# A change to a kernel

A Trainium2 kernel in raw Bass. Each change is traced through the code before it is run; then its result is given, and at the end why.

## The inputs

From the reference program:

~~~python
D_MODEL = 1024
BATCH = 1
SEQ = 256
DEPTH = 2
D_FF = 2816
NORM_EPS = 1e-6
NSA_HEADS = 8
NSA_KV_HEADS = 2
NSA_GROUP = NSA_HEADS // NSA_KV_HEADS
NSA_HEAD_DIM = 64
CMP_BLOCK = 32
CMP_STRIDE = 16
SEL_BLOCK = 64
SEL_TOPK = 16
WINDOW = 512
Q_BLOCK = 128
ROPE_THETA = 10000.0
FORCE_SCORE = 1e4
SSD_HEADS = 16
SSD_HEAD_DIM = 64
SSD_D_INNER = SSD_HEADS * SSD_HEAD_DIM
SSD_GROUPS = 2
SSD_STATE = 128
SSD_CONV = 4
SSD_CHUNK = 128
SSD_NORM_EPS = 1e-5
RWKV_HEAD_DIM = 64
RWKV_HEADS = D_MODEL // RWKV_HEAD_DIM
DECAY_LORA = 64
AAA_LORA = 64
GATE_LORA = 160
RWKV_GN_EPS = 64e-5
N_EVEN = (DEPTH + 1) // 2
N_ODD = DEPTH // 2
NSA_Q_W = NSA_HEADS * NSA_HEAD_DIM
NSA_KV_W = NSA_KV_HEADS * NSA_HEAD_DIM
SSD_XBC = SSD_D_INNER + 2 * SSD_GROUPS * SSD_STATE
IN_SPLITS = (NSA_Q_W, NSA_KV_W, NSA_KV_W, NSA_KV_W, NSA_KV_W, NSA_KV_W, NSA_KV_W,
             NSA_HEADS * 3, SSD_D_INNER, SSD_XBC, SSD_HEADS)
IN_WIDTH = sum(IN_SPLITS)
MIX_OUT_WIDTH = NSA_Q_W + SSD_D_INNER
def setup_inputs(seed=0):
    out = dict(first_inputs(seed))
    for name, value in second_inputs(seed + 1).items():
        if name != "x":
            out[name + "_2"] = value
    return out
def setup_inputs(seed=0):
    import zlib
    import numpy as np
    out = dict(_drawn_inputs(seed))
    spreads = {}
    factors = {'a_cmp_pe_k': 64.0,
     'a_cmp_pe_v': 8.0,
     'c_w1': 8.0,
     'c_w2': 8.0,
     'c_ln_b': 4.487,
     'gdn_norm_w_2': 64.0,
     'moe_group_b_2': 25.653,
     'moe_expert_b_2': 30.569}
    for name, (base, spread) in spreads.items():
        noise = np.random.default_rng([zlib.crc32(name.encode()), seed]).standard_normal(out[name].shape)
        drawn = base * np.exp(spread * noise) if base else spread * noise
        out[name] = __import__('jax').numpy.asarray(drawn.astype(out[name].dtype))
    for name, factor in factors.items():
        out[name] = (out[name] * factor).astype(out[name].dtype)
    return out
~~~

## The kernel

This version passes the check below. Parts that the changes do not touch are left out, as marked.

~~~python
from contextlib import ExitStack
import numpy as np
import concourse.bass as bass
import concourse.mybir as mybir
from concourse.alu_op_type import AluOpType as ALU
F32 = mybir.dt.float32
F32R = mybir.dt.float32r
ACT = mybir.ActivationFunctionType
AX = mybir.AxisListType.X
P = 128
D = 1024
T = 256
C = D // P
# ... lines 14 to 19 left out
FB = 256
# ... lines 21 to 28 left out
        self.at, self.parts, self.n, self.first = {}, [], 0, 0
# ... lines 30 to 33 left out
        self.at[name] = (self.n, a.shape[1])
# ... lines 35 to 47 left out
def shape_constants(pk, gains):
# ... lines 49 to 65 left out
    inv = (10000.0 ** (-np.arange(0, 64, 2, dtype=np.float32) / np.float32(64))).astype(np.float32)
# ... lines 67 to 86 left out
def lay_out(a):
# ... lines 88 to 90 left out
    def by_columns(w):
        for n in range(0, w.shape[1], FB):
            slots.append(columns_slot(w[:, n:n + FB]))
# ... lines 94 to 101 left out
    for layer in range(2):
# ... lines 103 to 131 left out
            pk.features("d_skip", np.repeat(a["b_d_skip"][0], 64))
            pk.features("ssd_norm", a["b_norm_w"][0])
# ... lines 134 to 145 stand in the diff
            lora = np.zeros((P, 2, D), np.float32)
            lora[:, 0], lora[:32, 1] = a["c_g2"][0][:P], a["c_g2"][0][P:]
            slots.append(lora.reshape(P, SLOT))
            by_rows(a["c_w_o"][0])
            for n in ("w0", "a0", "k_k", "k_a", "r_k", "ln_g", "ln_b"):
# ... lines 151 to 187 left out
        self.engine, self.stage, self.real = None, "", False
# ... lines 189 to 210 left out
    def up(self, name, *key):
        if not self.real:
            assert self.engine_of.setdefault(name, self.engine) == self.engine, name
            self.used_in.setdefault(name, set()).add(self.stage)
            self.raised.append((name, key))
            return None, 1
        return self.sems[name], 1
    def ge(self, name, *key):
        if not self.real:
            return None, 0
        return self.sems[name], self.values[name, key]
# ... lines 222 to 237 left out
    def take(self, e, key, *used_up, of=(4, 5, 6, 7)):
        b = of[self.turn % len(of)]
        self.turn += 1
        for signal in self.until.get(b, ()):
            e.wait_ge(*self.k.ge(*signal))
        self.until[b] = used_up
        self.place[key] = b
        return self.k.bank[b]
    def at(self, *key):
        return self.k.bank[self.place.get(key, 0)]
class Weights:
# ... lines 249 to 265 left out
    def take(self):
        self.to_use += 1
        return self.to_use - 1
# ... lines 269 to 272 left out
    def done(self, i, *signals):
        loc, mem, _ = self.where[i]
        self.load(loc, mem, *signals)
class Kernel:
    def __init__(self, nc, x_in, w_in, pack_in, out, n_slots, at, first):
# ... lines 278 to 282 left out
        self.up, self.ge = self.signals.up, self.signals.ge
# ... lines 284 to 286 left out
        sb = lambda n, s, t=F32: c.enter_context(nc.sbuf_tensor(n, s, t))
        self.ring = sb("weight_ring", [P, RING, SLOT])
# ... lines 289 to 292 left out
        self.unused = sb("unused_result", [P, 1])
        self.y_sums, self.y_part, self.y_dev, self.y_inv = (sb(m, [P, n]) for m, n in (("y_square_sums", 4), ("out_part", 2), ("out_deviation", 2), ("out_inverse", 2)))
# ... lines 295 to 301 stand in the diff
        self.weights = Weights(self, n_slots)
        for i in range(RING):
            self.weights.load(i, self.ring[:, i, :])
        self.stages = []
    def par(self, name, lo=0, n=None, rows=P):
        o, w = self.params_at[name]
        return self.pk[0:rows, o + lo:o + (w if n is None else lo + n)]
# ... lines 309 to 359 left out
        run("PE", self.tensor_program)
# ... lines 361 to 373 left out
        on = {"PE": block.tensor, "DVE": block.vector, "ACT": block.scalar, "POOL": block.gpsimd, "SP": block.sync}
# ... lines 375 to 379 left out
def halves(ps, m=2):
    return ps[:, :].rearrange("p (m t) -> p m t", m=m)
def column_half(w, n):
# ... lines 383 to 385 left out
class Stage:
# ... lines 387 to 393 left out
    def sb(self, name, shape, dtype=F32, stack=None):
        return (stack or self.mem).enter_context(self.k.nc.sbuf_tensor(f"{name}_{self.n}", shape, dtype))
    def begun(self):
        return (self.k.stages[self.n - 1].y_key(3),) if self.n else ()
    def begin(self, e):
        for signal in self.begun():
            e.wait_ge(*self.k.ge(*signal))
        if self.n == 1:
            e.wait_ge(self.k.params_in, 16)
# ... lines 403 to 408 left out
    def early_act(self, e):
        self.begin(e)
    def early_dve(self, e):
        self.begin(e)
    def early_pool(self, e):
        self.begin(e)
# ... lines 415 to 423 left out
        ps = k.banks.take(e, (self.n, key), ("deviation", self.n, key))
# ... lines 425 to 465 left out
    def back_act(self, e, scale=1.0):
# ... lines 467 to 483 left out
    def back_dve(self, e, gain, scale=1.0):
# ... lines 485 to 509 left out
    def product_buffers(self, stack, chunks=C, depth=3):
        self.x_r = self.sb(f"source_hi_lo{len(self.units)}", [P, 2, chunks, T], F32R, stack)
        self.w_r = self.sb(f"weight_hi_lo{len(self.units)}", [P, depth, 2, D], F32R, stack)
        self.depth, self.unit0 = depth, len(self.units)
    def plan_units(self, n_slots, half, on_pool=0):
        k = self.k
        for _ in range(n_slots):
            i = k.weights.take()
            for n in range(2):
                u = len(self.units)
                self.units.append((i, half(k.weights.mem(i), n), self.w_r[:, (u - self.unit0) % self.depth], u - self.depth if u - self.depth >= self.unit0 else None))
                if u - self.unit0 < on_pool:
                    self.on_pool.add(u)
            k.weights.done(i, self.lo_key(u))
# ... lines 524 to 527 left out
    def split_act(self, e, u):
        k = self.k
        i, src, w, before = self.units[u]
        e.wait_ge(*k.weights.landed(i))
        if before is not None:
            e.wait_ge(*k.ge("unit", self.n, before))
        e.activation(self.shaped(w[:, 0, :], src), src, ACT.Copy).then_inc(*k.up("weights_hi", self.n, u))
    def split_lo(self, e, u):
        k = self.k
        i, src, w, before = self.units[u]
        e.wait_ge(*k.ge("weights_hi", self.n, u))
        e.tensor_tensor(self.shaped(w[:, 1, :], src), src, self.shaped(w[:, 0, :], src).bitcast(F32), ALU.subtract).then_inc(*k.up(*self.lo_key(u)))
    def split_dve(self, e, u):
        if u not in self.on_pool:
            self.split_lo(e, u)
    def split_pool(self, e, u):
        if u in self.on_pool:
            self.split_lo(e, u)
    def source_act(self, e, tag, src, signals, free=None, bias=None):
        k = self.k
        for c in range(len(signals)):
            if free is not None and c == 0:
                e.wait_ge(*k.ge(*free))
            if signals[c] is not None:
                e.wait_ge(*k.ge(*signals[c]))
            if bias is None:
                e.activation(self.x_r[:, 0, c, :], src[:, c, :], ACT.Copy).then_inc(*k.up("source_hi", self.n, tag, c))
            else:
                e.activation(self.x_r[:, 0, c, :], src[:, c, :], ACT.Identity, bias=bias[:, c:c + 1]).then_inc(*k.up("source_hi", self.n, tag, c))
    def source_lo(self, e, tag, src, c, bias=None):
        k = self.k
        e.wait_ge(*k.ge("source_hi", self.n, tag, c))
        if bias is None:
            e.tensor_tensor(self.x_r[:, 1, c, :], src[:, c, :], self.x_r[:, 0, c, :].bitcast(F32), ALU.subtract).then_inc(*k.up("source_lo", self.n, tag, c))
        else:
            e.scalar_tensor_tensor(out=self.x_r[:, 1, c, :], in0=src[:, c, :], scalar=bias[:, c:c + 1], in1=self.x_r[:, 0, c, :].bitcast(F32),
                                   op0=ALU.add, op1=ALU.subtract).then_inc(*k.up("source_lo", self.n, tag, c))
    def source_dve(self, e, tag, src, chunks=C):
        for c in range(chunks):
            self.source_lo(e, tag, src, c)
# ... lines 568 to 571 left out
    def columns_pe(self, e, u, ps, tag=None):
        k, w = self.k, self.units[u][2]
        e.wait_ge(*k.ge(*self.lo_key(u)))
        for c in range(C):
            if tag is not None:
                e.wait_ge(*k.ge("source_lo", self.n, tag, c))
            cut = slice(c * P, (c + 1) * P)
            mm = self.mm3(e, ps, (w[:, 0, cut], w[:, 1, cut]), (self.x_r[:, 0, c, :], self.x_r[:, 1, c, :]), c == 0, c == C - 1)
        mm.then_inc(*k.up("unit", self.n, u))
    def out_rows_pe(self, e, first, tag, chunks=C):
# ... lines 582 to 594 left out
class Ffn(Stage):
# ... lines 596 to 603 left out
        self.x_r = self.sb("x_hi_lo", [P, 2, C, T], F32R)
# ... lines 605 to 643 left out
    def split_gate_up_act(self, e, j):
        k, n = self.k, self.n
        for m in range(2):
            src, hi, lo = self.gate_up_parts(j, m)
# ... lines 648 to 651 left out
    def split_gate_up_lo(self, e, j):
        k, n = self.k, self.n
        for m in range(2):
            src, hi, lo = self.gate_up_parts(j, m)
            e.wait_ge(*k.ge("weights_hi", n, "gate_up", j, m))
            e.tensor_tensor(lo, src, hi.bitcast(F32), ALU.subtract).then_inc(*k.up(*self.lo_key("gate_up", j, m)))
    def split_down_act(self, e, b, fc):
        k, n = self.k, self.n
        src, hi, lo = self.down_parts(b, fc)
# ... lines 661 to 664 left out
    def split_down_lo(self, e, b, fc):
        k, n = self.k, self.n
        src, hi, lo = self.down_parts(b, fc)
        e.wait_ge(*k.ge("weights_hi", n, "down", b, fc))
        e.tensor_tensor(lo, src, hi.bitcast(F32), ALU.subtract).then_inc(*k.up(*self.lo_key("down", b, fc)))
    def split_act(self, e, split):
        (self.split_gate_up_act if len(split) == 1 else self.split_down_act)(e, *split)
    def split_dve(self, e, split):
        (self.split_gate_up_lo if len(split) == 1 else self.split_down_lo)(e, *split)
    def early_act(self, e):
        self.begin(e)
        self.split_gate_up_act(e, 0)
# ... lines 677 to 735 left out
    def early_pool(self, e):
        self.begin(e)
        self.split_gate_up_lo(e, 0)
# ... lines 739 to 769 left out
        ps = [self.gate_up_bank(e, 0, q) for q in range(TT)]
# ... lines 771 to 788 left out
        ps = k.banks.take(e, (n, "x_sums"), ("x_deviation", n), of=(7,))
# ... lines 790 to 796 left out
        ps = k.banks.take(e, (n, "hidden_T", b), ("hidden_lo", n, b), of=(7,))
# ... lines 798 to 835 left out
class Conv(Stage):
    TAPS = 3
    def setup(self):
        k, K = self.k, self.TAPS
# ... lines 840 to 856 left out
    def early_act(self, e):
        self.begin(e)
        self.split_act(e, 0)
# ... lines 860 to 884 left out
    def dve(self, e):
        k, n, K = self.k, self.n, self.TAPS
# ... lines 887 to 915 left out
    def early_pool(self, e):
        self.begin(e)
        self.split_pool(e, 0)
    def pool(self, e):
        k, n, K = self.k, self.n, self.TAPS
# ... lines 921 to 927 left out
class Moe(Stage):
# ... lines 929 to 932 left out
    def setup(self):
        k, sb = self.k, self.sb
# ... lines 935 to 948 left out
        inner = ExitStack()
# ... lines 950 to 987 left out
        ps = k.banks.take(e, (n, "logits_T"), ("logits_T", n), of=(0,))
# ... lines 989 to 998 left out
        ps = k.banks.take(e, (n, "logits"), ("logits_biased", n), of=(1,))
# ... lines 1000 to 1030 left out
    def router_dve(self, e):
# ... lines 1032 to 1038 left out
        best, psel, m1, m2, g1, g2, top = (s[:, :, j:j + 1] for j in range(7))
        g2 = s[:, :, 5:6]
        tmp, grp, tmp2, els, e1, e2, rest, both = (s[:, :, 8 * j:8 * j + 8] for j in range(1, 9))
        ps = k.banks.at(n, "logits")[:, 0:T].rearrange("p (q f) -> p q f", q=TT)
# ... lines 1043 to 1093 left out
        (i_g, w_g), (i_u, w_u), _ = self.shared_slots[u // 2]
        ps = k.banks.take(e, (n, "shared", u), ("shared_hidden", n, u, 0), of=(4 + u % 3,))
# ... lines 1096 to 1128 left out
        ps = k.banks.take(e, (n, "ranks"), ("over_capacity", n), of=(7,))
# ... lines 1130 to 1137 left out
        ps = k.banks.at(n, "ranks")
# ... lines 1139 to 1183 left out
        ps = k.banks.take(e, (n, "gather", g, m), ("packed_h", n, g, m))
# ... lines 1185 to 1202 left out
        ps = k.banks.take(e, (n, "packed", p), ("packed_hidden", n, p))
# ... lines 1204 to 1228 left out
        ps = k.banks.take(e, (n, "turned", p), ("turned", n, p), ("place_gates", n, p), ("scatter", n, p))
# ... lines 1230 to 1238 left out
        ps = k.banks.at(n, "turned", p)
# ... lines 1240 to 1254 left out
        ps = k.banks.take(e, (n, "down", p, m), ("expert_lo", n, p, m))
# ... lines 1256 to 1462 left out
class Inverse:
# ... lines 1464 to 1466 left out
    def at(self, buf, nt, tag, nt_signal, t_free, nl_free):
        self.buf, self.nt, self.tag, self.nt_signal, self.t_free, self.nl_free = buf, nt, tag, nt_signal, t_free, nl_free
        return self
# ... lines 1470 to 1492 left out
        ps = k.banks.take(e, self.key("xt", l), ("inv_new_tt", *self.key(l)))
# ... lines 1494 to 1516 left out
    def dve(self, e, s):
# ... lines 1518 to 1525 left out
        elif s % 2 == 0:
            l, last = (s + 1) // 2, (s + 1) // 2 == len(self.levels) - 1
            e.wait_ge(*k.ge("inv_products", *self.key(l)))
            if not last:
                if l > 1:
                    e.wait_ge(*k.ge("inv_new_t", *self.key(l - 1)))
                e.tensor_tensor(b["t"][:, :, :], b["t"][:, :, :], heads4(k.banks.at(*self.key("tx", l))), ALU.subtract).then_inc(*k.up("inv_new_t", *self.key(l)))
            if l > 1:
                e.wait_ge(*k.ge("inv_new_tt", *self.key(l - 1)))
            e.tensor_tensor(b["tt"][:, :, :], b["tt"][:, :, :], heads4(k.banks.at(*self.key("xt", l))), ALU.subtract).then_inc(*k.up("inv_new_tt", *self.key(l)))
# ... lines 1536 to 1548 left out
class Modulation:
# ... lines 1550 to 1559 left out
    def fill(self, e, engine, pieces):
        done = self.written.get(engine, 0)
        for p in range(done, min(done + pieces, 2 * self.SLOTS + 1)):
            if engine == "PE":
                self.piece_pe(e, p)
            elif engine == "ACT" and p < 2 * self.SLOTS:
                self.piece_act(e, p)
            elif engine == "DVE" and p in (self.SLOTS, 2 * self.SLOTS):
                self.layer_dve(e, p // self.SLOTS - 1)
        self.written[engine] = min(done + pieces, 2 * self.SLOTS + 1)
# ... lines 1570 to 1590 left out
    def piece_act(self, e, p):
# ... lines 1592 to 1595 left out
        e.activation(k.mod_rows[:, p % 2, :], k.bank[1 + p % 2][:, 0:FB], ACT.Copy).then_inc(*k.up("mod_row", p))
    def layer_dve(self, e, i):
        k, mod, g = self.k, self.k.mod[i], self.k.gain
        part = lambda m: mod[:, m * C:(m + 1) * C]
        e.wait_ge(*k.ge("mod_column", (i + 1) * self.SLOTS - 1))
        e.tensor_tensor(mod[:, :], k.bank[0][:, 0:6 * C], k.par(f"ada_b{i}"), ALU.add).then_inc(*k.up("mod_summed", i))
# ... lines 1602 to 1606 left out
class Rwkv(Stage):
    KAPPA = float(np.exp(-0.5))
    LEVELS = (1, 2, 4, 8, 16, 32)
    def setup(self):
        k, sb, w = self.k, self.sb, self.k.weights
        self.r, self.kk_, self.v, self.sg, self.a = (sb(m, [P, C, T]) for m in ("r", "k", "v", "decay", "a"))
        self.g_hid, self.pend = sb("gate_hidden", [P, 2, T]), sb("chunk_decay", [P, C, 4])
        self.units = []
# ... lines 1615 to 1630 stand in the diff
        inner.close()
# ... lines 1632 to 1637 stand in the diff
        self.W, self.Stmp = isb("W", [P, 4, P]), isb("state_sum", [P, 4, P])
        inner.close()
        self.inverses = [Inverse(self, self.LEVELS, par) for par in range(2)]
        i = w.take()
        self.gate_w = (i, w.mem(i))
        self.out0 = len(self.units)
        self.product_buffers(self.mem)
        self.x_r_out = self.x_r
# ... lines 1646 to 1666 stand in the diff
            ps = k.banks.take(e, (n, tag, m), (empty, n, tag, m))
# ... lines 1668 to 1677 stand in the diff
            e.wait_ge(*k.weights.landed(i))
# ... lines 1679 to 1686 stand in the diff
            if h == 0:
                e.wait_ge(*k.weights.landed(i))
# ... lines 1689 to 1703 stand in the diff
        self.mod.fill(e, "PE", 99)
        self.heads_pe(e, "mean", k.y, ("y", n, 3), "y_less_mean")
        self.heads_pe(e, "var", self.a, ("y_squares", n), "y_var")
# ... lines 1707 to 1713 left out
        e.wait_ge(*k.ge("mod_summed", 1))
        self.out_rows_pe(e, self.out0, "out")
# ... lines 1716 to 1760 stand in the diff
        self.mod.fill(e, "ACT", 99)
        d, sq = self.sg, self.a
        self.use_out_buffers()
        self.split_act(e, self.out0)
        self.split_act(e, self.out0 + 1)
        e.wait_ge(*k.ge("y_less_mean", n, "mean", 3))
        e.activation(al(sq), al(d), ACT.Square).then_inc(*k.up("y_squares", n))
        e.wait_ge(*k.ge("y_var", n, "var", 3))
        e.activation(al(sq), al(sq), ACT.Ln).then_inc(*k.up("y_log", n))
        e.wait_ge(*k.ge("y_log", n))
        e.activation(al(sq), al(sq), ACT.Exp, scale=-0.5).then_inc(*k.up("y_inverse", n))
        self.source_act(e, "out", d, [("gated", n, c) for c in range(C)])
# ... lines 1773 to 1834 stand in the diff
        self.mod.fill(e, "DVE", 99)
        d, sq, y = self.sg, self.a, k.y
        self.use_out_buffers()
        self.split_dve(e, self.out0)
        self.split_dve(e, self.out0 + 1)
        for m in range(4):
            two = slice(2 * m, 2 * m + 2)
            e.wait_ge(*k.ge("head_sums", n, "mean", m))
            e.scalar_tensor_tensor(out=d[:, two, :], in0=halves(k.banks.at(n, "mean", m)), scalar=-1.0 / 64, in1=y[:, two, :], op0=ALU.mult, op1=ALU.add).then_inc(*k.up("y_less_mean", n, "mean", m))
        for m in range(4):
            two = slice(2 * m, 2 * m + 2)
            e.wait_ge(*k.ge("head_sums", n, "var", m))
            e.tensor_scalar(sq[:, two, :], halves(k.banks.at(n, "var", m)), 1.0 / 64, 64e-5, ALU.mult, ALU.add).then_inc(*k.up("y_var", n, "var", m))
        e.wait_ge(*k.ge("y_inverse", n))
        e.tensor_tensor(al(d), al(d), al(sq), ALU.mult).then_inc(*k.up("y_normed", n))
# ... lines 1850 to 1854 left out
            e.tensor_tensor(d[:, c, :], d[:, c, :], k.banks.at(n, "gate", c)[:, 0:T], ALU.mult).then_inc(*k.up("gated", n, c))
        self.source_dve(e, "out", d)
        for u in range(self.out0, self.out0 + 6):
            self.split_dve(e, u + 2)
# ... lines 1859 to 1874 stand in the diff
            for q in range(TT):
                self.block_pool(e, sg, q)
        for c in range(C):
            e.wait_ge(*k.ge("y_affine", n, c))
            e.tensor_tensor(self.sg[:, c, :], self.sg[:, c, :], k.h[:, c, :], ALU.add).then_inc(*k.up("bonus_added", n, c))
# ... lines 1880 to 1882 left out
    MASKED = (("nt", "t", "A", "before64", -1.0), ("nl", "x", "A", "before64", 1.0), ("rb", "t", "R", "upto64", 1.0), ("rk", "x", "R", "upto64", 1.0))
    def it(self, sg, q):
        return 2 * sg + q
# ... lines 1886 to 1888 left out
    def block_pe(self, e, sg, q):
# ... lines 1890 to 1892 left out
        A, R = self.sg, self.r
        if it == 0:
            e.wait_ge(*k.ge("B", n))
            e.wait_ge(*k.ge("R", n))
# ... lines 1897 to 1901 left out
        for par in range(2):
            bf = self.bufs[par]
            for dst, L, Rh, mask, sign in self.MASKED:
# ... lines 1905 to 1909 left out
                mm.then_inc(*k.up("masked_product", n, it, par, dst))
        for par in range(2):
# ... lines 1912 to 1918 left out
        inv = [self.begin_inverse(par, it) for par in range(2)]
# ... lines 1920 to 1923 left out
        for j in (2 * q, 2 * q + 1):
            self.mod.fill(e, "PE", 2)
            s_now = self.S[j % 2]
            if j:
                ps = k.banks.take(e, (n, "AS", it, j), ("W", n, it, j))
                e.wait_ge(*k.ge("state", n, sg, j))
# ... lines 1930 to 1932 left out
            for par in range(2):
# ... lines 1934 to 1938 left out
                e.wait_ge(*k.ge(*inv[par].done()))
# ... lines 1940 to 1951 left out
            if j % 2:
# ... lines 1953 to 1955 left out
                for m in range(4):
# ... lines 1957 to 1962 left out
                    for par in range(2):
                        f = slice(par * 64, par * 64 + 64)
                        e.matmul(o[f], self.U[:, m, f], self.bufs[par]["rb"][:, m, :], start=False, stop=False, skip_group_check=True)
                        mm = e.matmul(o[f], self.tok["V"][:, m, f], self.bufs[par]["rk"][:, m, :], start=False, stop=par == 1, skip_group_check=True)
                mm.then_inc(*k.up("y_product", n, it))
# ... lines 1968 to 1974 stand in the diff
        for par in range(2):
            f = slice(par * 64, par * 64 + 64)
            e.wait_ge(*k.ge("lak_v", n, it, par))
            e.activation(self.lv[:, :, f], heads4(k.banks.at(n, "lv", it, par))[:, :, f], ACT.Copy).then_inc(*k.up("LakV", n, it, par))
        inv = [self.begin_inverse(par, it) for par in range(2)]
        for s in range(inv[0].steps):
            self.mod.fill(e, "ACT", 1)
            for v in inv:
                v.act(e, s)
        for j in (2 * q, 2 * q + 1):
            self.mod.fill(e, "ACT", 2)
            rows = slice((j % 2) * 64, (j % 2) * 64 + 64)
            for par in range(2):
# ... lines 1988 to 1991 left out
                e.activation(self.U_half[j % 2][rows, :, o], heads4(k.banks.at(n, "U", it, j, par))[rows, :, o], ACT.Copy).then_inc(*k.up("U_half", n, it, j, par))
            if j % 2:
                e.wait_ge(*k.ge("y_product", n, it))
                e.activation(k.y[:, 4 * sg:4 * sg + 4, q * P:(q + 1) * P], heads4(k.banks.at(n, "y", it)), ACT.Copy).then_inc(*k.up("y", n, it))
    def block_dve(self, e, sg, q):
        k, n, it = self.k, self.n, self.it(sg, q)
        tq = slice(q * P, (q + 1) * P)
        if it == 0:
            e.wait_ge(*k.ge("B", n))
        else:
            e.wait_ge(*k.ge("y", n, it - 1))
        for par in range(2):
            bf = self.bufs[par]
            for name, src in (("t", self.a), ("x", self.kk_)):
                e.tensor_scalar(bf[name][:, :, :], src[:, 4 * sg:4 * sg + 4, tq], self.rows_of(par), None, ALU.mult).then_inc(*k.up("head_rows", n, it, par, name))
            for dst, L, Rh, mask, sign in self.MASKED:
                e.wait_ge(*k.ge("masked_product", n, it, par, dst))
                e.scalar_tensor_tensor(out=bf[dst][:, :, :], in0=heads4(k.banks.at(n, dst, it, par)), scalar=sign, in1=four(k.par(mask)),
                                       op0=ALU.mult, op1=ALU.mult).then_inc(*k.up("masked", n, it, par, dst))
        inv = [self.begin_inverse(par, it) for par in range(2)]
# ... lines 2012 to 2015 left out
        for j in (2 * q, 2 * q + 1):
# ... lines 2017 to 2022 left out
            if j < 3:
                e.wait_ge(*k.ge("state_products", n, it, j))
                e.tensor_tensor(self.Stmp[:, :, :], heads4(k.banks.at(n, "S", it, j)), four(k.par("half_ones")), ALU.mult).then_inc(*k.up("state_sum", n, it, j, 0))
                e.wait_ge(*k.ge("state_sum", n, it, j, 0))
                if j:
                    e.wait_ge(*k.ge("state", n, sg, j))
# ... lines 2029 to 2032 left out
                e.tensor_tensor(s_next[:, :, :], self.Stmp[:, :, :], self.pend[:, 4 * sg:4 * sg + 4, j:j + 1].to_broadcast([P, 4, P]),
                                ALU.mult).then_inc(*k.up("state", n, sg, j + 1))
    def block_pool(self, e, sg, q):
# ... lines 2036 to 2042 left out
        for i in range(2):
            cols = k.par("cols_half", P * i, P).unsqueeze(1).to_broadcast([P, 4, P])
            e.tensor_tensor(self.R_half[i][:, :, :], self.r[:, 4 * sg:4 * sg + 4, tq], cols, ALU.mult).then_inc(*k.up("R_half", n, it, i))
        inv = [self.begin_inverse(par, it) for par in range(2)]
# ... lines 2047 to 2055 left out
class NsaSsd(Stage):
    TAPS, N_CMP, HEADS, DEEP = 4, 15, 16, 4
    SCALE = 64.0 ** -0.5
    def setup(self):
        k, w, K = self.k, self.k.weights, self.TAPS
# ... lines 2061 to 2071 left out
        self.x_r_in = self.x_r
# ... lines 2073 to 2101 left out
        sb = self.sb
# ... lines 2103 to 2139 left out
        ps = k.banks.take(e, (n, "rotate", u), ("rope_sin", n, u))
        e.wait_ge(*k.ge("qkv", n, u))
        e.matmul(ps[:, 0:T], k.par("turn"), self.roped(u), start=True, stop=True).then_inc(*k.up("rotated", n, u))
    def inputs_act(self, e):
        k, n, K = self.k, self.n, self.TAPS
# ... lines 2145 to 2174 left out
    def inputs_dve(self, e):
        k, n, K = self.k, self.n, self.TAPS
# ... lines 2177 to 2411 left out
        ps = k.banks.take(e, (n, "cumsum"), ("decay_less", n))
# ... lines 2413 to 2422 left out
        ps = k.banks.take(e, (n, "B_tok"), ("B_tok", n))
# ... lines 2424 to 2543 left out
        ps = k.banks.at(n, "cumsum")
# ... lines 2545 to 2577 left out
        self.x_r = self.x_r_in
# ... lines 2579 to 2581 left out
        self.x_r = self.x_r_out
# ... lines 2583 to 2585 left out
    def early_act(self, e):
        self.begin(e)
        self.split_act(e, 0)
# ... lines 2589 to 2592 left out
        self.x_r = self.x_r_in
# ... lines 2594 to 2600 left out
        self.x_r = self.x_r_out
# ... lines 2602 to 2607 left out
        self.x_r = self.x_r_in
# ... lines 2609 to 2614 left out
        self.x_r = self.x_r_out
# ... lines 2616 to 2619 left out
    def early_pool(self, e):
        self.begin(e)
        self.split_pool(e, 0)
# ... lines 2623 to 2627 left out
class Delta(Stage):
    TAPS, H = 4, 8
    LEVELS = (1, 2, 4, 8, 16, 32, 64)
    NAMES = ("nt", "attn", "t", "tt", "x", "nl", "dec", "k_tok", "vb", "kg", "qd", "state")
    def setup(self):
        k, K = self.k, self.TAPS
        sb = self.sb
# ... lines 2635 to 2637 left out
        inner = ExitStack()
        self.raw, self.taps = self.sb("qkv_raw", [P, 2, K - 1 + T], F32, inner), self.sb("qkv_taps", [P, 2, T], F32, inner)
        self.product_buffers(inner)
        self.x_r_in = self.x_r
# ... lines 2642 to 2646 left out
        inner = ExitStack()
# ... lines 2648 to 2666 left out
    def inputs_act(self, e):
        k, n, K = self.k, self.n, self.TAPS
# ... lines 2669 to 2689 left out
    def inputs_dve(self, e):
        k, n, K = self.k, self.n, self.TAPS
# ... lines 2692 to 2709 left out
        ps = k.banks.take(e, (n, "cumsum"), ("decay_less", n))
# ... lines 2711 to 2719 left out
        ps = k.banks.take(e, (n, tag, m), empty)
# ... lines 2721 to 2732 left out
        for x, dst in enumerate((self.q_T, self.k_T)):
# ... lines 2734 to 2756 left out
        ps = k.banks.at(n, "cumsum")
# ... lines 2758 to 2761 left out
        for x, (dst, s2) in enumerate(((self.q_T, float(P)), (self.k_T, 1.0))):
# ... lines 2763 to 2863 left out
        at = lambda m: heads4(k.banks.at(m, *key))
# ... lines 2865 to 2949 left out
        self.x_r = self.x_r_in
# ... lines 2951 to 2956 left out
        self.x_r = self.x_r_out
        self.out_rows_pe(e, self.out0, "out")
        self.back_pe(e)
    def early_act(self, e):
        self.begin(e)
        self.split_act(e, 0)
# ... lines 2963 to 2966 left out
        self.x_r = self.x_r_in
# ... lines 2968 to 2977 left out
        self.x_r = self.x_r_out
# ... lines 2979 to 2985 left out
        self.x_r = self.x_r_in
# ... lines 2987 to 2995 left out
        self.x_r = self.x_r_out
# ... lines 2997 to 3000 left out
    def early_pool(self, e):
        self.begin(e)
        self.split_pool(e, 0)
# ... lines 3004 to 3043 left out
~~~

## The check

Each version is built for the chip and then run in the instruction-level simulator with its race detector on. The run must end, and the outputs must be finite and agree with the reference within bounds. A version can fail by a data race, a semaphore race, a deadlock, NaN or inf, wrong values, a read of memory that it has not written, or a refusal by the build. The simulator fills memory that was never written with NaN and refuses most reads of bytes that still belong to an earlier tile. The race detector takes semaphore waits and drains, with what follows from them, as order. Queue order serves between TensorE's matmuls and transposes, except in the row-tile case below; on another engine it does not order a compute instruction's write after an earlier compute instruction's read, whatever the distance. It also counts as data races, when nothing orders them, two engines on one PSUM bank and 32-partition quadrant, reads included; two matmuls from different row tiles of one tiling mode into one bank and quadrant; and two Pool instructions in which different Q7 cores both read or both write the same 16 partitions, the cores being counted from each operand's start partition. A wait on an engine's compute instruction covers its earlier compute instructions. Most reads of SBUF or PSUM bytes last written under another tensor's name are refused, padding included.

## Change 1, to the kernel above

~~~diff
--- before.py
+++ after.py
@@ -134,12 +134,13 @@
         else:
             for n in range(6):
                 pk.features(f"mu{n}", a["c_mu"][0, n])
+            by_columns(a["c_w_k"][0])
             by_columns(np.concatenate([a["c_w1"][0], a["c_a1"][0]], 1))
             by_columns(a["c_g1"][0])
             lora = np.zeros((P, 2, D), np.float32)
             lora[:64, 0], lora[:64, 1] = a["c_w2"][0], a["c_a2"][0]
             slots.append(lora.reshape(P, SLOT))
-            for n in ("r", "k", "v"):
+            for n in ("r", "v"):
                 by_columns(a[f"c_w_{n}"][0])
             for i in range(2):
                 by_columns(a["ada_w_2"][i])
@@ -295,7 +296,6 @@
         self.flags = sb("overflows", [P, 2], mybir.dt.int32)
         self.cs = sb("silu_c", [P, C])
         self.mod = [sb(f"mod{i}", [P, 6 * C]) for i in range(2)]
-        self.mod_rows = sb("mod_rows", [P, 2, FB])
         self.gain = sb("mod_gain", [P, 2, 4, C])
         self.bank = [c.enter_context(nc.psum_tensor(f"bank{i}", [P, 512], F32)) for i in range(8)]
         self.banks = Banks(self)
@@ -1615,16 +1615,17 @@
         inner = ExitStack()
         isb = lambda m, s: self.sb(m, s, F32, inner)
         self.xx, self.m0, self.m1 = isb("x_shifted", [P, C, T]), isb("mixed0", [P, C, T]), isb("mixed1", [P, C, T])
-        self.hw, self.one_less = isb("lora_hidden", [P, 2, T]), isb("one_less_ka", [P, C])
-        self.product_buffers(inner, depth=2)
+        self.hw, self.one_less = self.m0[:, 0:2, :], isb("one_less_ka", [P, C])
+        self.product_buffers(inner, depth=3)
         self.x_r_in = self.x_r
+        self.plan_units(4, column_half)
         s = [w.take() for _ in range(3)]
         self.lora = [(i, w.mem(i)) for i in s[:2]]
         w.done(s[0], ("lora_hidden", self.n, 1))
         w.done(s[1], ("lora_hidden", self.n, 3))
         self.lora.append((s[2], w.mem(s[2])))
         w.done(s[2], ("lora_out", self.n, 1, C - 1))
-        for _ in range(3):
+        for _ in range(2):
             self.plan_units(4, column_half)
         self.mod = Modulation(k, self.n)
         k.modulation = self.mod
@@ -1632,6 +1633,7 @@
         inner = ExitStack()
         self.tok = {m: isb(f"{m}_tokens", [P, 4, P]) for m in "BKV"}
         self.bufs = [{m: isb(f"{m}{par}", [P, 4, P]) for m in ("nt", "rb", "rk", "t", "tt", "x", "nl")} for par in range(2)]
+        k.mod_rows = isb("mod_rows", [P, 2, FB])
         self.lv, self.S = isb("LakV", [P, 4, P]), [isb(f"state{i}", [P, 4, P]) for i in range(2)]
         self.U = isb("U", [P, 4, P])
         self.U_half, self.V_half, self.R_half = ([isb(f"{m}_half{i}", [P, 4, P]) for i in range(2)] for m in "UVR")
@@ -1646,21 +1648,15 @@
         self.plan_units(1, row_half)
         w.done(i, ("gate_out", self.n, C - 1))
         self.plan_units(3, row_half)
-    MIXES = ((1, 0), (4, 1), (5, 0), (0, 1), (2, 0), (3, 1))
-    def mix_free(self, x):
-        n = self.n
-        return (None, None, ("lora_hidden", n, 0), ("lora_hidden", n, 1), ("lora_hidden", n, 3), ("source_lo", n, 0, C - 1))[x]
-    def mix_dve(self, e, x):
-        k, n = self.k, self.n
-        mu, b = self.MIXES[x]
-        if x == 0:
-            e.wait_ge(*k.ge("x_shifted", n, 1))
-        if self.mix_free(x) is not None:
-            e.wait_ge(*k.ge(*self.mix_free(x)))
-        for c in range(C):
-            e.scalar_tensor_tensor(out=(self.m0, self.m1)[b][:, c, :], in0=self.xx[:, c, :], scalar=k.par(f"mu{mu}")[:, c:c + 1], in1=k.h[:, c, :],
-                                   op0=ALU.mult, op1=ALU.add).then_inc(*k.up("mixed", n, x, c))
-    HIDDEN = ((0, 0, 0, 64, ACT.Tanh), (1, 0, 64, 64, ACT.Copy), (2, 1, 0, 128, ACT.Sigmoid), (2, 1, 128, 32, ACT.Sigmoid))
+    MU = (2, 1, 4, 5, 0, 3)
+    def mixed(self, x):
+        return (self.m0, self.sg, self.a, self.k.y, self.r, self.v)[x]
+    def mix_dve(self, e, x, c):
+        k = self.k
+        e.scalar_tensor_tensor(out=self.mixed(x)[:, c, :], in0=self.xx[:, c, :], scalar=k.par(f"mu{self.MU[x]}")[:, c:c + 1], in1=k.h[:, c, :],
+                               op0=ALU.mult, op1=ALU.add).then_inc(*k.up("mixed", self.n, x, c))
+    SOURCES = (0, 4, 5)
+    HIDDEN = ((1, 0, 0, 64, ACT.Tanh), (2, 0, 64, 64, ACT.Copy), (3, 1, 0, 128, ACT.Sigmoid), (3, 1, 128, 32, ACT.Sigmoid))
     def heads_pe(self, e, tag, src, signal, empty, lhs="half_ones"):
         k, n = self.k, self.n
         for m in range(4):
@@ -1668,10 +1664,17 @@
             if m == 0:
                 e.wait_ge(*k.ge(*signal))
             e.matmul(ps[:, :], k.par(lhs), src[:, 2 * m:2 * m + 2, :], start=True, stop=True).then_inc(*k.up("head_sums", n, tag, m))
+    def unit_pe(self, e, u):
+        k, n = self.k, self.n
+        ps = k.banks.take(e, (n, "unit", u), ("rkv", n, u))
+        self.columns_pe(e, u, ps[:, 0:T], u // 8 if u % 8 == 0 else None)
     def pe(self, e):
         k, n = self.k, self.n
         self.begin(e)
         self.norm_pe(e)
+        self.x_r = self.x_r_in
+        for u in range(8):
+            self.unit_pe(e, u)
         for h, (x, s, lo, m, fn) in enumerate(self.HIDDEN):
             i, w = self.lora[s]
             ps = k.banks.take(e, (n, "hidden", h), ("lora_act", n, h))
@@ -1679,8 +1682,9 @@
             for c in range(C):
                 if h < 3:
                     e.wait_ge(*k.ge("mixed", n, x, c))
-                mm = e.matmul(ps[0:m, 0:T], w[:, c * FB + lo:c * FB + lo + m], (self.m0, self.m1)[self.MIXES[x][1]][:, c, :], start=c == 0, stop=c == C - 1)
+                mm = e.matmul(ps[0:m, 0:T], w[:, c * FB + lo:c * FB + lo + m], self.mixed(x)[:, c, :], start=c == 0, stop=c == C - 1)
             mm.then_inc(*k.up("lora_hidden", n, h))
+        self.heads_pe(e, "kk", self.xx, ("kk_squared", n), "kk_sums")
         i, w = self.lora[2]
         for h in range(2):
             e.wait_ge(*k.ge("lora_act", n, h))
@@ -1689,15 +1693,9 @@
             for c in range(C):
                 ps = k.banks.take(e, (n, "lora", h, c), ("lora_sigmoid", n, h, c))
                 e.matmul(ps[:, 0:T], w[0:64, h * D + c * P:h * D + (c + 1) * P], self.hw[0:64, h, :], start=True, stop=True).then_inc(*k.up("lora_out", n, h, c))
-        self.x_r = self.x_r_in
-        for u in range(24):
-            ps = k.banks.take(e, (n, "unit", u), ("rkv", n, u))
-            self.columns_pe(e, u, ps[:, 0:T], u // 8 if u % 8 == 0 else None)
-        self.mod.fill(e, "PE", 5)
-        self.heads_pe(e, "kk", self.xx, ("kk_squared", n), "kk_sums")
-        self.mod.fill(e, "PE", 5)
-        self.heads_pe(e, "bonus", self.xx, ("rk_scaled", n, C - 1), "bonus")
-        self.mod.fill(e, "PE", 2)
+        for u in range(8, 24):
+            self.unit_pe(e, u)
+        self.heads_pe(e, "bonus", self.m0, ("rk_scaled", n, C - 1), "bonus")
         for sg in range(2):
             for q in range(TT):
                 self.block_pe(e, sg, q)
@@ -1716,45 +1714,62 @@
         self.back_pe(e)
     def use_out_buffers(self):
         self.x_r = self.x_r_out
+    def early_act(self, e):
+        self.begin(e)
+        self.split_act(e, 0)
+    def unit_act(self, e, u):
+        k, n, c = self.k, self.n, u % 8
+        if u + self.depth - 1 < 24:
+            self.split_act(e, u + self.depth - 1)
+        e.wait_ge(*k.ge("unit", n, u))
+        e.activation((self.kk_, self.r, self.v)[u // 8][:, c, :], k.banks.at(n, "unit", u)[:, 0:T], ACT.Copy).then_inc(*k.up("rkv", n, u))
     def act(self, e):
         k, n = self.k, self.n
         al = lambda x: x[:, :, :]
+        kk, inv, gs = self.m1, self.xx, self.sg
         e.activation(k.cs[:, :], k.par("c"), ACT.Silu).then_inc(*k.up("silu_c"))
         self.norm_act(e)
+        self.x_r = self.x_r_in
+        for u in range(1, self.depth - 1):
+            self.split_act(e, u)
+        self.source_act(e, 0, self.mixed(0), [("mixed", n, 0, c) for c in range(C)])
+        for u in range(8):
+            self.unit_act(e, u)
+            e.wait_ge(*k.ge("rkv", n, u))
+            e.activation(kk[:, u, :], self.kk_[:, u, :], ACT.Copy, scale=k.par("k_k")[:, u:u + 1]).then_inc(*k.up("kk_scaled", n, u))
+        e.wait_ge(*k.ge("mixed", n, 5, C - 1))
+        e.wait_ge(*k.ge("kk_scaled", n, C - 1))
+        e.activation(al(inv), al(kk), ACT.Square).then_inc(*k.up("kk_squared", n))
         for h, (x, s, lo, m, fn) in enumerate(self.HIDDEN):
+            if h == 2:
+                self.source_act(e, 1, self.mixed(4), [("mixed", n, 4, c) for c in range(C)], ("unit", n, 7))
             e.wait_ge(*k.ge("lora_hidden", n, h))
             e.activation((self.hw if h < 2 else self.g_hid)[0:m, h % 2, :], k.banks.at(n, "hidden", h)[0:m, 0:T], fn).then_inc(*k.up("lora_act", n, h))
         for h, (dst, bias) in enumerate(((self.sg, "w0"), (self.a, "a0"))):
             for c in range(C):
                 e.wait_ge(*k.ge("lora_out", n, h, c))
                 e.activation(dst[:, c, :], k.banks.at(n, "lora", h, c)[:, 0:T], ACT.Sigmoid, bias=k.par(bias)[:, c:c + 1]).then_inc(*k.up("lora_sigmoid", n, h, c))
-        self.x_r = self.x_r_in
-        for g, dst in enumerate((self.r, self.kk_, self.v)):
-            self.source_act(e, g, (self.m0, self.m1)[self.MIXES[3 + g][1]], [("mixed", n, 3 + g, c) for c in range(C)], ("unit", n, 8 * g - 1) if g else None)
-            if g == 0:
-                self.split_act(e, 0)
-            for c in range(C):
-                u = 8 * g + c
-                if u + 1 < 24:
-                    self.split_act(e, u + 1)
-                e.wait_ge(*k.ge("unit", n, u))
-                e.activation(dst[:, c, :], k.banks.at(n, "unit", u)[:, 0:T], ACT.Copy).then_inc(*k.up("rkv", n, u))
-        gs, kk, t3, t4 = self.m0, self.m1, self.xx, k.y
-        self.mod.fill(e, "ACT", 5)
-        e.wait_ge(*k.ge("sum_before", n))
-        e.activation(al(t4), al(t4), ACT.Exp, scale=-self.KAPPA).then_inc(*k.up("decay_before", n))
-        e.wait_ge(*k.ge("kk_scaled", n, C - 1))
-        e.activation(al(t3), al(kk), ACT.Square).then_inc(*k.up("kk_squared", n))
-        e.wait_ge(*k.ge("kk_sums", n, "kk", 3))
-        e.activation(al(t3), al(t3), ACT.Ln, scale=65536.0).then_inc(*k.up("kk_log", n))
-        e.wait_ge(*k.ge("kk_log", n))
-        e.activation(al(t3), al(t3), ACT.Exp, scale=-0.5).then_inc(*k.up("kk_inverse", n))
-        self.mod.fill(e, "ACT", 5)
-        e.wait_ge(*k.ge("A", n))
-        e.activation(al(t4), al(gs), ACT.Exp, scale=self.KAPPA).then_inc(*k.up("growth", n))
-        e.wait_ge(*k.ge("K", n))
-        e.activation(al(t3), al(gs), ACT.Exp, scale=-self.KAPPA).then_inc(*k.up("decay", n))
-        self.mod.fill(e, "ACT", 2)
+        for u in range(8, 24):
+            if u == 16:
+                self.source_act(e, 2, self.mixed(5), [("mixed", n, 5, c) for c in range(C)], ("unit", n, 15))
+            self.unit_act(e, u)
+            if u == 8:
+                e.wait_ge(*k.ge("kk_sums", n, "kk", 3))
+                e.activation(al(inv), al(inv), ACT.Ln, scale=65536.0).then_inc(*k.up("kk_log", n))
+            elif u == 9:
+                e.wait_ge(*k.ge("kk_log", n))
+                e.activation(al(inv), al(inv), ACT.Exp, scale=-0.5).then_inc(*k.up("kk_inverse", n))
+            elif u == 10:
+                e.wait_ge(*k.ge("log_sums", n, C - 1))
+                e.activation(al(k.h), al(gs), ACT.Exp, scale=self.KAPPA).then_inc(*k.up("growth", n))
+            elif u == 11:
+                e.activation(al(k.y), al(gs), ACT.Exp, scale=-self.KAPPA).then_inc(*k.up("decay", n))
+            elif u in (12, 13):
+                if u == 12:
+                    e.wait_ge(*k.ge("one_less", n))
+                    e.wait_ge(*k.ge("lora_sigmoid", n, 1, C - 1))
+                for c in range(4 * (u - 12), 4 * (u - 12) + 4):
+                    e.activation(self.m0[:, c, :], self.a[:, c, :], ACT.Identity, scale=k.par("k_a")[:, c:c + 1], bias=self.one_less[:, c:c + 1]).then_inc(*k.up("k_factor", n, c))
         for sg in range(2):
             for q in range(TT):
                 self.block_act(e, sg, q)
@@ -1773,62 +1788,80 @@
         for u in range(self.out0, self.out0 + 6):
             self.split_act(e, u + 2)
         self.back_act(e)
+    def unit_dve(self, e, u):
+        if u + self.depth - 1 < 24:
+            self.split_dve(e, u + self.depth - 1)
     def dve(self, e):
         k, n = self.k, self.n
         h, al = k.h, lambda x: x[:, :, :]
+        kk, inv, gs, growth, decay, factor = self.m1, self.xx, self.sg, k.h, k.y, self.m0
+        sg, a, r, v, kx = self.sg, self.a, self.r, self.v, self.kk_
+        chunks = lambda x: x[:, :, :].rearrange("p c t -> p (c t)").rearrange("p (b t) -> p b t", t=64)
+        self.x_r = self.x_r_in
+        self.split_dve(e, 0)
         self.norm_dve(e, k.par("a1_gain2"))
         e.wait_ge(*k.ge("h_scaled", n, C - 1))
         e.tensor_tensor(self.xx[:, :, 1:], h[:, :, 0:T - 1], h[:, :, 1:], ALU.subtract).then_inc(*k.up("x_shifted", n, 0))
         e.tensor_scalar(self.xx[:, :, 0:1], h[:, :, 0:1], -1.0, None, ALU.mult).then_inc(*k.up("x_shifted", n, 1))
-        for x in range(4):
-            self.mix_dve(e, x)
-        self.x_r = self.x_r_in
-        for g in range(3):
-            self.source_dve(e, g, (self.m0, self.m1)[self.MIXES[3 + g][1]])
-            if g == 0:
-                self.split_dve(e, 0)
-            for c in range(C):
-                u = 8 * g + c
-                if u + 1 < 24:
-                    self.split_dve(e, u + 1)
-            if g < 2:
-                self.mix_dve(e, 4 + g)
-        gs, kk, t3, t4 = self.m0, self.m1, self.xx, k.y
-        sg, a, r, v, kx = self.sg, self.a, self.r, self.v, self.kk_
-        self.mod.fill(e, "DVE", 5)
-        e.wait_ge(*k.ge("rkv", n, 23))
-        for c in range(C):
-            e.tensor_tensor_scan(gs[:, c, :], k.par("not_first64"), sg[:, c, :], 0.0, ALU.mult, ALU.add).then_inc(*k.up("log_sums", n, c))
-            e.tensor_scalar(kk[:, c, :], kx[:, c, :], k.par("k_k")[:, c:c + 1], None, ALU.mult).then_inc(*k.up("kk_scaled", n, c))
+        e.wait_ge(*k.ge("x_shifted", n, 1))
+        for c in range(C + 2):
+            if c < C:
+                self.mix_dve(e, 0, c)
+            if c >= 2:
+                self.source_lo(e, 0, self.mixed(0), c - 2)
+        for u in range(1, self.depth - 1):
+            self.split_dve(e, u)
+        e.tensor_scalar(self.one_less[:, :], k.par("k_a"), -1.0, 1.0, ALU.mult, ALU.add).then_inc(*k.up("one_less", n))
+        for u in range(8):
+            self.unit_dve(e, u)
+            for x in range(5 * u, 5 * u + 5):
+                self.mix_dve(e, 1 + x // C, x % C)
+        self.source_dve(e, 1, self.mixed(4))
         for m in range(4):
             e.wait_ge(*k.ge("head_sums", n, "kk", m))
-            e.tensor_scalar(t3[:, 2 * m:2 * m + 2, :], halves(k.banks.at(n, "kk", m)), 1e-24, None, ALU.max).then_inc(*k.up("kk_sums", n, "kk", m))
-        self.mod.fill(e, "DVE", 5)
-        e.wait_ge(*k.ge("kk_inverse", n))
-        e.scalar_tensor_tensor(out=al(kk), in0=al(kk), scalar=256.0, in1=al(t3), op0=ALU.mult, op1=ALU.mult).then_inc(*k.up("kk", n))
-        e.wait_ge(*k.ge("kk", n))
-        e.wait_ge(*k.ge("decay_before", n))
-        e.scalar_tensor_tensor(out=al(sg), in0=al(kk), scalar=-1.0, in1=al(t4), op0=ALU.mult, op1=ALU.mult).then_inc(*k.up("A", n))
-        e.tensor_scalar(self.one_less[:, :], k.par("k_a"), -1.0, 1.0, ALU.mult, ALU.add).then_inc(*k.up("one_less", n))
-        e.wait_ge(*k.ge("one_less", n))
+            e.tensor_scalar(inv[:, 2 * m:2 * m + 2, :], halves(k.banks.at(n, "kk", m)), 1e-24, None, ALU.max).then_inc(*k.up("kk_sums", n, "kk", m))
         for c in range(C):
-            e.tensor_scalar(t3[:, c, :], a[:, c, :], k.par("k_a")[:, c:c + 1], self.one_less[:, c:c + 1], ALU.mult, ALU.add).then_inc(*k.up("k_factor", n, c))
-        e.wait_ge(*k.ge("k_factor", n, C - 1))
-        e.tensor_tensor(al(kx), al(kx), al(t3), ALU.mult).then_inc(*k.up("k_scaled", n))
-        e.wait_ge(*k.ge("k_scaled", n))
-        e.tensor_tensor(al(t3), al(r), al(kx), ALU.mult).then_inc(*k.up("rk", n))
-        e.wait_ge(*k.ge("rk", n))
-        for c in range(C):
-            e.tensor_scalar(t3[:, c, :], t3[:, c, :], k.par("r_k")[:, c:c + 1], None, ALU.mult).then_inc(*k.up("rk_scaled", n, c))
+            e.wait_ge(*k.ge("lora_sigmoid", n, 0, c))
+            e.tensor_tensor_scan(gs[:, c, :], k.par("not_first64"), sg[:, c, :], 0.0, ALU.mult, ALU.add).then_inc(*k.up("log_sums", n, c))
+        for u in range(8, 24):
+            if u == 16:
+                self.source_dve(e, 2, self.mixed(5))
+            self.unit_dve(e, u)
+            if u == 10:
+                e.wait_ge(*k.ge("kk_inverse", n))
+                e.scalar_tensor_tensor(out=al(kk), in0=al(kk), scalar=256.0, in1=al(inv), op0=ALU.mult, op1=ALU.mult).then_inc(*k.up("kk", n))
+            elif u == 12:
+                e.wait_ge(*k.ge("kk", n))
+                e.wait_ge(*k.ge("decay", n))
+                e.scalar_tensor_tensor(out=chunks(sg)[:, :, 1:], in0=chunks(kk)[:, :, 1:], scalar=-1.0, in1=chunks(decay)[:, :, 0:63], op0=ALU.mult, op1=ALU.mult).then_inc(*k.up("A", n, 0))
+                e.tensor_scalar(chunks(sg)[:, :, 0:1], chunks(kk)[:, :, 0:1], -1.0, None, ALU.mult).then_inc(*k.up("A", n, 1))
+            elif u == 13:
+                e.wait_ge(*k.ge("k_factor", n, C - 1))
+                e.tensor_tensor(al(a), al(a), al(growth), ALU.mult).then_inc(*k.up("a_grown", n))
+            elif u == 14:
+                e.wait_ge(*k.ge("a_grown", n))
+                e.tensor_tensor(al(a), al(a), al(kk), ALU.mult).then_inc(*k.up("B", n))
+            elif u == 15:
+                e.tensor_tensor(al(kx), al(kx), al(factor), ALU.mult).then_inc(*k.up("k_scaled", n))
+            elif u in (17, 18):
+                if u == 17:
+                    e.wait_ge(*k.ge("k_scaled", n))
+                for c in range(4 * (u - 17), 4 * (u - 17) + 4):
+                    e.wait_ge(*k.ge("rkv", n, 8 + c))
+                    e.scalar_tensor_tensor(out=factor[:, c, :], in0=r[:, c, :], scalar=k.par("r_k")[:, c:c + 1], in1=kx[:, c, :], op0=ALU.mult, op1=ALU.mult).then_inc(*k.up("rk_scaled", n, c))
+            elif u == 19:
+                e.wait_ge(*k.ge("rk_scaled", n, C - 1))
+                e.tensor_tensor(al(kx), al(kx), al(growth), ALU.mult).then_inc(*k.up("K", n))
+            elif u == 20:
+                e.tensor_tensor(al(r), al(r), al(decay), ALU.mult).then_inc(*k.up("R", n))
+            elif u == 21:
+                e.tensor_copy(self.pend[:, :, :], decay[:, :, 63:T:64]).then_inc(*k.up("chunk_decay", n))
         for m in range(4):
+            e.wait_ge(*k.ge("rkv", n, 16 + 2 * m + 1))
+            if m == 0:
+                e.wait_ge(*k.ge("K", n))
             e.wait_ge(*k.ge("head_sums", n, "bonus", m))
             e.tensor_tensor(h[:, 2 * m:2 * m + 2, :], v[:, 2 * m:2 * m + 2, :], halves(k.banks.at(n, "bonus", m)), ALU.mult).then_inc(*k.up("bonus", n, "bonus", m))
-        e.wait_ge(*k.ge("growth", n))
-        e.tensor_tensor(al(kx), al(kx), al(t4), ALU.mult).then_inc(*k.up("K", n))
-        self.mod.fill(e, "DVE", 2)
-        e.wait_ge(*k.ge("decay", n))
-        e.tensor_tensor(al(r), al(r), al(t3), ALU.mult).then_inc(*k.up("R", n))
-        e.tensor_copy(self.pend[:, :, :], t3[:, :, 63:T:64]).then_inc(*k.up("chunk_decay", n))
         for sg_ in range(2):
             for q in range(TT):
                 self.block_dve(e, sg_, q)
@@ -1859,16 +1892,7 @@
         self.back_dve(e, k.par("a1_gain3"), 1.0)
     def pool(self, e):
         k, n = self.k, self.n
-        al = lambda x: x[:, :, :]
-        gs, kk, t4, a = self.m0, self.m1, k.y, self.a
-        e.wait_ge(*k.ge("log_sums", n, C - 1))
-        e.tensor_tensor(al(t4), al(gs), al(self.sg), ALU.subtract).then_inc(*k.up("sum_before", n))
-        e.wait_ge(*k.ge("k_factor", n, C - 1))
-        e.tensor_tensor(al(a), al(kk), al(a), ALU.mult).then_inc(*k.up("b", n))
-        e.wait_ge(*k.ge("b", n))
-        e.wait_ge(*k.ge("growth", n))
-        e.tensor_tensor(al(a), al(a), al(t4), ALU.mult).then_inc(*k.up("B", n))
-        e.wait_ge(*k.ge("chunk_decay", n))
+        e.wait_ge(*k.ge("bonus", n, "bonus", 3))
         for i in range(2):
             e.memset(self.U_half[i][:, :, :], 0.0).then_inc(*k.up("U_zeros", n, i))
         for sg in range(2):
@@ -1968,7 +1992,7 @@
     def block_act(self, e, sg, q):
         k, n, it = self.k, self.n, self.it(sg, q)
         if it == 0:
-            e.wait_ge(*k.ge("chunk_decay", n))
+            e.wait_ge(*k.ge("bonus", n, "bonus", 3))
         for name in "BKV":
             e.wait_ge(*k.ge("turned_tokens", n, it, name))
             e.activation(self.tok[name][:, :, :], heads4(k.banks.at(n, name, it)), ACT.Copy).then_inc(*k.up("tokens", n, it, name))
~~~

### Trace

1. Hunks in order.
 - `lay_out`: the `c_w_k` columns move ahead of the lora slots, then r, v.
 - Kernel: the global `mod_rows` goes.
 - Rwkv setup: `hw` becomes a view of `m0`, depth 2 becomes 3, and `plan_units` is split 4 | 3 takes | 4+4. `mod_rows` moves into the second `inner`.
 - `MIXES` becomes `MU`/`mixed`: the sources are m0, sg, a, k.y, r, v.
 - pe: units 0-7, hidden, kk sums, lora out, units 8-23, bonus from m0. Three early `mod.fill` calls go.
 - act: splits run two ahead. `kk_scaled`, `growth` (k.h), `decay` (k.y) and `k_factor` (m0) are issued here.
 - dve: scan in place in sg; A in two pieces; a_grown, B, K, R.
 - pool: its arithmetic goes; it and `block_act` wait on `("bonus", n, "bonus", 3)`.

2. Weight order. The layout gives k(4), w1|a1, g1, lora, r(4), v(4), ada. Setup does `plan_units(4)`, three takes, two `plan_units(4)`, then `Modulation`. Units 0-7 are k, 8-15 r, 16-23 v, and `(self.kk_, self.r, self.v)[u // 8]` agrees. MU = (2,1,4,5,0,3) gives k, w, a, g, r, v; HIDDEN takes x = 1, 2, 3, 3 for w, a, g, g. Values match.

3. Does depth 3 let a split overwrite weights in use? Unit u writes slot u % 3 and `before` is u-3; `split_act` waits on that unit. Trip u=0: ACT splits 2, no wait. Trip u=10: splits 12 after unit 9. Trip u=21: splits 23 after unit 20. Split 0 is early, split 1 follows the norm. The later `product_buffers(self.mem)` also leaves `self.depth` at 3. `split_lo` waits on `weights_hi`, which carries the same order.

4. Does `hw` on m0 collide with the k source? ACT writes `hw` after `lora_hidden` 0. PE reached that after unit 0 had waited on `source_lo` 0 for all eight chunks, and those waited on `source_hi`. So both readers of m0 have finished. PE then reads hw in lora out; ACT's next write of m0 is `k_factor` at u=12, after lora_sigmoid(1,7), itself after lora_out(1,7). At u=17 DVE overwrites m0 with rk only after `k_scaled`, its last reader. PE reads it for bonus after rk_scaled 7.

5. The other borrowed buffers. `lora_sigmoid` writes sg and a only after PE has passed all hidden matmuls, since lora out follows them on its queue and matmuls complete in order. r: unit 8 waits on every `source_lo` 1 before ACT writes r. v: unit 16 likewise. k.y is read by hidden 2 and 3; `decay` at u=11 follows ACT's wait on lora_hidden 3. k.h is read by DVE mixes; ACT waited on `mixed` 5, chunk 7, before `kk_squared`, so both `kk_squared` into xx and `growth` into k.h are ordered.

6. In-place DVE work. The Trainium skill (VectorE) warns that the drain does not make same-engine read-after-write safe, so each link needs a wait.
 - The scan reads and writes sg chunk by chunk after lora_sigmoid(0,c).
 - kk at u=10 waits on kk_inverse.
 - A at u=12 waits on kk and decay; decay follows growth on ACT, so sg has lost both readers.
 - a_grown waits on k_factor 7; B waits on a_grown.
 - k_scaled: `factor` is covered by k_factor 7, and that later ACT instruction covers rkv 0-7.
 - rk waits on k_scaled and rkv 8+c; K waits on rk_scaled 7; R rests on that wait, rk being r's last reader.
 - bonus waits on K before overwriting growth in h.

7. Is A still the exclusive sum? The view has b = 8·4 chunks of 64 columns. Columns 1..63 take decay at 0..62; column 0 takes −kk, the factor being exp(0). The old sum_before equals that.

8. Deadlock walk. DVE at u=7 has issued mix 39 (x=5, c=7), which frees ACT's `kk_squared`; its split 9 needs ACT `unit_act(7)`, earlier on ACT. PE hidden 0-3 take banks freed by rkv 4-7; kk sums need lora_act 0-3; ACT does source 1 between h=1 and h=2, needing only mixed 4 and unit 7. Lora out needs kk_sums, which DVE issues after source 1. DVE's u=8 needs only the scan and ACT's split 10. u=12 needs decay, issued after unit 11, whose low part came at DVE u=9. u=13 needs ACT u=13, i.e. unit 13, split at DVE u=11. u=16 needs unit 15, split at u=13. No cycle.

9. Removed waits before the blocks. DVE used to wait on rkv 23 early; now only the bonus loop does. Can PE read v for tokens too soon? `banks.take` closes it: units 20-23 and bonus 0-3 use the same four banks, so bonus takes wait on rkv 20-23. PE's `R` wait covers A, B and K. ACT and Pool wait on bonus 3, covering R and chunk_decay. DVE writes `bf["t"]` over the first inner only after K, head_sums bonus 3, and, through PE units 22 and 23, its own last splits.

10. `mod_rows` in the second inner. Could the tail `fill(99)` overlap out buffers? ACT fills one per inverse step plus four per block. `Inverse.steps` is left out; `dve` counts l=(s+1)//2 over six levels, so about 11 steps and 15 fills per block, 60 for four against 48 pieces. The rows finish in block 3, before y_product 3, which ACT waits on. First writes come after bonus 3. The piece shift is the same for each engine.

11. Space. First inner: xx, m0, m1 24 KiB, x_r 16, w_r 24, about 64 KiB against 58 before; second about 60. Less 2 KiB global, this stage's peak rises about 4 KiB. The base and ring size are left out, so the total cannot be formed.

12. Operands. `ACT.Copy` with `scale=k.par("k_k")[:, u:u + 1]` is a per-partition scale, which ACTIVATE takes by the Trainium skill's ScalarE page. Signal names each stay on one engine: kk_scaled and k_factor ACT only, B and A DVE only.

13. Forecast: no broken order was found. The riskiest access is PE's token read of v, closed by `ps = k.banks.take(e, (n, tag, m), (empty, n, tag, m))` waiting on rkv 23. What remains is the unformable space total, so a pass is expected.

Verdict before the run: it passes the check (chance of passing: 79 in 100).

### Result

The version passed the check. It also gave the right result on a Trainium2 chip.

## Why change 1 passed

A near version failed with a data race:

~~~text
RaceCondition: Single-core race (core 0)
WRITE(weight_ring) without proper synchronization with prior op READ(weight_ring) which is Pool instruction #35, but this WRITE is only synchronized with Pool instructions through #34. The current op is SDMA packets on HWDGE queue of SP (qSPDynamicHW) engines 0,1,2,3,4,5,6,7,8,9,10,11,12,13,14,15 (#131 on engine 0).
Prior Instruction I-34160 :  PL TensorTensor wait:S[weights_hi]>=239 out=[dt.float32r@weight_hi_lo0_4_set+1024:[[6144, 128], [1, 1024]]] in=[dt.float32@weight_ring_set+4096:[[12288, 128], [256, 8], [1, 128]], dt.float32@weight_hi_lo0_4_set:[[6144, 128], [1, 1024]]] op=AluOpType.subtract  update:S[weights_lo_p]++1
[cut]
~~~

From that version to this one:

~~~diff
--- before.py
+++ after.py
@@ -1619,5 +1619,5 @@
         self.product_buffers(inner, depth=3)
         self.x_r_in = self.x_r
-        self.plan_units(4, column_half, 1)
+        self.plan_units(4, column_half)
         s = [w.take() for _ in range(3)]
         self.lora = [(i, w.mem(i)) for i in s[:2]]
@@ -1798,4 +1798,6 @@
         sg, a, r, v, kx = self.sg, self.a, self.r, self.v, self.kk_
         chunks = lambda x: x[:, :, :].rearrange("p c t -> p (c t)").rearrange("p (b t) -> p b t", t=64)
+        self.x_r = self.x_r_in
+        self.split_dve(e, 0)
         self.norm_dve(e, k.par("a1_gain2"))
         e.wait_ge(*k.ge("h_scaled", n, C - 1))
@@ -1803,5 +1805,4 @@
         e.tensor_scalar(self.xx[:, :, 0:1], h[:, :, 0:1], -1.0, None, ALU.mult).then_inc(*k.up("x_shifted", n, 1))
         e.wait_ge(*k.ge("x_shifted", n, 1))
-        self.x_r = self.x_r_in
         for c in range(C + 2):
             if c < C:
@@ -1890,7 +1891,4 @@
             self.split_dve(e, u + 2)
         self.back_dve(e, k.par("a1_gain3"), 1.0)
-    def early_pool(self, e):
-        self.begin(e)
-        self.split_pool(e, 0)
     def pool(self, e):
         k, n = self.k, self.n
~~~

The riskiest point is the reload of a weight ring slot. `plan_units` hands each slot to two units and then calls `k.weights.done(i, self.lo_key(u))` once, with `u` the second unit. The reload therefore names only that unit's subtract. This is enough because `self.plan_units(4, column_half)` puts no unit on Pool: `split_dve` issues both subtracts on DVE in unit order, and by the check's rule a wait on an engine's compute instruction covers its earlier compute instructions. ACT's reads are covered because `split_lo` waits on `weights_hi`.

The near version passed `1` as `on_pool`, so unit 0's subtract went to Pool through `early_pool`, while unit 1's stayed on DVE. DVE's signal for unit 1 says nothing about Pool's subtract for unit 0. The message fits: the unordered reader is Pool #35, I-34160, subtracting from `weight_ring` at +4096 with rows of 256 and runs of 128, which is the first column half of a slot. It raises `weights_lo_p`. The SP write was synchronized with Pool only through #34. The version that passes drops the argument and `early_pool`, and adds `self.split_dve(e, 0)`. The rule comes from the check; the missing order is in the code and the message.

The trace in hindsight. The forecast was right. Steps 3 to 9 close the real risks in the reused buffers, and Step 6's chain of waits carries most of that. The gap is the weight ring: Step 3 follows only the reuse of the split buffers, through `before`, and no step follows `k.weights.done` to the reload, where the near version broke. The riskiest access named in Step 13, PE's read of v, is properly closed, but it is not where the near version raced. Step 10 rested on left-out lines for the number of inverse steps, and Step 11 could not form the space total. The result settles both doubts for this build.

To carry over. When one of two units sharing a weight slot moves to another engine, check that the signals given for the slot's reload cover the last read on each engine, since a wait on one engine's later unit does not cover the other's.
